# A change to a kernel

A Trainium2 kernel in raw Bass. Each change is traced through the code before it is run; then its result is given, and at the end why.

## The inputs

From the reference program:

~~~python
D_MODEL = 1024
BATCH = 1
SEQ = 1024
DEPTH = 1
A_HEADS = 4
A_QK_DIM = 64
A_WIDTH = A_HEADS * 2 * A_QK_DIM
Q_BLOCK = 128
N_BUCKETS = 32
MAX_DISTANCE = 128
B_HEADS = 4
B_HEAD_DIM = 64
B_WIDTH = B_HEADS * B_HEAD_DIM
B_DECAY_LORA = 64
B_AAA_LORA = 64
B_GATE_LORA = 128
B_LNX_EPS = 64e-5
C_GROUPS = 4
C_GROUP_DIM = 64
C_WIDTH = C_GROUPS * C_GROUP_DIM
CHUNK = 128
A_COLS = 3 * A_WIDTH
B_COLS = 3 * B_WIDTH + B_DECAY_LORA + B_AAA_LORA + B_GATE_LORA
C_COLS = 2 * C_WIDTH
IN_COLS = A_COLS + B_COLS + C_COLS
MIX_WIDTH = A_WIDTH + B_WIDTH + C_WIDTH
N_EXPERTS = 64
TOP_K = 8
N_GROUPS = 8
TOPK_GROUPS = 4
EXPERTS_PER_GROUP = N_EXPERTS // N_GROUPS
D_EXPERT = 256
D_SHARED = 256
ROUTED_SCALE = 2.5
EXPERT_BLOCK = 256
RMS_EPS = 1e-6
kernel_name = 'hybrid_diffattn_rwkv7_gmlp_moe_block'
~~~

The reference program's inputs, by name, type and shape:

~~~text
x: float32 [1, 1024, 1024]
c: float32 [1, 1024]
w_ada: float32 [1, 1024, 6144]
b_ada: float32 [1, 6144]
norm_pre_mix: float32 [1, 1024]
norm_post_mix: float32 [1, 1024]
norm_pre_ffn: float32 [1, 1024]
norm_post_ffn: float32 [1, 1024]
w_in: float32 [1, 1024, 3072]
w_out: float32 [1, 1024, 1024]
rel_bias_table: float32 [32, 4]
diff_lambda: float32 [1, 4, 64]
diff_subln: float32 [1, 128]
rwkv_mu: float32 [1, 1024]
rwkv_w0: float32 [1, 256]
rwkv_w2: float32 [1, 64, 256]
rwkv_a0: float32 [1, 256]
rwkv_a2: float32 [1, 64, 256]
rwkv_g2: float32 [1, 128, 256]
rwkv_k_k: float32 [1, 256]
rwkv_k_a: float32 [1, 256]
rwkv_r_k: float32 [1, 4, 64]
rwkv_lnx_g: float32 [1, 256]
rwkv_lnx_b: float32 [1, 256]
gmlp_ln_g: float32 [1, 256]
gmlp_ln_b: float32 [1, 256]
gmlp_w_s: float32 [1, 4, 128, 128]
gmlp_b_s: float32 [1, 4, 128]
router_w: float32 [1, 1024, 64]
router_bias: float32 [1, 64]
exp_w1: float32 [1, 64, 1024, 256]
exp_w3: float32 [1, 64, 1024, 256]
exp_w2: float32 [1, 64, 256, 1024]
shared_w1: float32 [1, 1024, 256]
shared_w3: float32 [1, 1024, 256]
shared_w2: float32 [1, 256, 1024]
~~~

## The kernel

This version passes the check below. Parts that the changes do not touch are left out, as marked.

~~~python
import concourse.bass as bass
from concourse import mybir
from contextlib import ExitStack
import math
import numpy as np
F32 = mybir.dt.float32
F32R = mybir.dt.float32r
ALU = mybir.AluOpType
ACT = mybir.ActivationFunctionType
AX = mybir.AxisListType
P = 128
D = 1024
S = 1024
NT = S // P
KC = D // P
BANK = 512
# ... lines 17 to 33 left out
        self.eng, self.sem, self.n = eng, sem, 0
# ... lines 35 to 42 left out
def project(nc, io, dr, keep):
# ... lines 44 to 50 left out
    with ExitStack() as ctx:
        sb = lambda n, s, dt=F32: ctx.enter_context(nc.sbuf_tensor(n, s, dt))
        spent = keep["spent"]
        def sem(n):
            spent.append(ctx.enter_context(nc.semaphore(n)))
            return spent[-1]
        hT = [sb(f"hT_{n}", [P, KC, S], F32R) for n in ("high", "low")]
# ... lines 58 to 72 left out
        bank = [ctx.enter_context(nc.psum_tensor(f"pbank{n}", [P, BANK], F32)) for n in range(8)]
# ... lines 74 to 81 left out
        ident, upper, eps = keep["ident"], keep["upper"], keep["eps"]
# ... lines 83 to 112 left out
        pieces = [slice(2 * i, 2 * i + 2) for i in range(4)]
        block = ctx.enter_context(nc.Block())
        @block.sync
        def _(sp):
            rows = lambda name: io[name][0].rearrange("(n p) -> n p", p=P)
            for at, name, n in ((0, "b_ada", 48), (48, "norm_pre_mix", 8), (56, "norm_post_mix", 8), (64, "norm_pre_ffn", 8),
                                (72, "norm_post_ffn", 8), (80, "c", 8)):
                sp.dma_start(stack[at:at + n, :], rows(name)).then_inc(stack_in, 16)
# ... lines 121 to 125 left out
            def load_group(g):
                for i, k in enumerate(pieces):
                    sp.dma_start(w_raw[g % 2][:, k, :], w_view[:, k, COLS[g]:COLS[g] + BANK]).then_inc(w_in[g % 2][i], 16)
# ... lines 129 to 136 left out
            def store_pb(u):
                sp.wait_ge(proj_read, u + 1)
                g, t = u // UNITS, u % UNITS
                sp.dma_start(dr["pb"][t * P + 1:(t + 1) * P + 1, (g - PB0) * BANK:(g - PB0 + 1) * BANK], pb[u % 2][:]).then_inc(pb_out[u % 2], 16)
# ... lines 141 to 170 left out
            sp.dma_start(mix_mu[:], io["rwkv_mu"][0:1, :].partition_broadcast(P)).then_inc(mu_in, 16)
# ... lines 172 to 176 left out
            sp.dma_start(dr["rows"][0, HALF:].rearrange("(n p) -> n p", p=P), modT[:]).then_inc(rows_out, 16)
# ... lines 178 to 200 left out
        def _(act):
# ... lines 202 to 205 left out
            def split(g, i):
                act.wait_ge(w_in[g % 2][i], g // 2 * 16 + 16)
                act.copy(w_high[g % 2][:, pieces[i], :], w_raw[g % 2][:, pieces[i], :]).then_inc(high_done, 1)
            for b in range(2):
# ... lines 210 to 215 left out
                for k in range(KC):
# ... lines 217 to 220 left out
                    act.activation(hT[0][:, k, b * BANK:(b + 1) * BANK], at[:], ACT.Identity, scale=col, bias=add).then_inc(hT_high, 1)
# ... lines 222 to 227 left out
            def evacuate(u):
# ... lines 229 to 231 left out
                if g == Z:
                    act.copy(z[:, n, :], src[:]).then_inc(proj_read, 1)
                elif g in (PB0, PB1):
                    if u >= PB0 * UNITS + 2:
                        act.wait_ge(pb_out[u % 2], 16 * ((u - PB0 * UNITS) // 2))
                    act.copy(pb[u % 2][:], src[:]).then_inc(proj_read, 1)
                elif g == V:
                    act.copy(keep["v"][:, n, :], src[:]).then_inc(proj_read, 1)
                else:
# ... lines 241 to 247 left out
                    else:
                        act.copy(dst, src[:]).then_inc(proj_read, 1)
# ... lines 250 to 266 left out
        def _(dve):
# ... lines 268 to 299 left out
            def low(g, i):
                dve.wait_ge(high_done, g * 4 + i + 1)
                tt(w_low[g % 2][:, pieces[i], :], w_raw[g % 2][:, pieces[i], :], w_high[g % 2][:, pieces[i], :], ALU.subtract).then_inc(low_done, 1)
            for b in range(2):
                if b:
                    normalize_x(b)
                for k in range(KC):
# ... lines 307 to 314 left out
                    tt(hT[1][:, k, s], whole, hT[0][:, k, s], ALU.subtract).then_inc(hT_low, 1)
# ... lines 316 to 373 left out
            def bias_of(h):
                dve.wait_ge(bias_mm, h + 1)
                step.then(dve.tensor_copy(st[:, 0:1], ps_s[:, 0:1]))
                ts(bias_rows[:, h, :], ps_s[:, 0:3 * P], st[:, 0:1], None, ALU.subtract).then_inc(bias_rows_ready, 1)
# ... lines 378 to 403 left out
        def _(pe):
            mm = pe.matmul
            pe.wait_ge(stack_in, 16 * 6)
            pe.transpose(ps_m[:, 0:88], stack[:], ident[0:88, 0:88]).then_inc(stack_T, 1)
# ... lines 408 to 425 left out
            PASSES = ((0, 0), (0, 1), (1, 0))
            for u in range(6 * UNITS):
# ... lines 428 to 469 left out
                if u == 5 * UNITS + 3:
                    pe.wait_ge(mod_ready, 2)
                    pe.transpose(ps_m[0:4 * KC, P:2 * P], mod[:], ident[:]).then_inc(mod_T, 1)
# ... lines 473 to 483 left out
def attend(nc, io, dr, keep):
    with ExitStack() as ctx:
        sb = lambda n, s: ctx.enter_context(nc.sbuf_tensor(n, s, F32))
        cleared, keep["spent"] = keep["spent"], []
        spent = keep["spent"]
        def sem(n):
            spent.append(ctx.enter_context(nc.semaphore(n)))
            return spent[-1]
        ident, qT, kT, v, bias = keep["ident"], keep["qT"], keep["kT"], keep["v"], keep["bias"]
# ... lines 493 to 496 left out
        aT = [sb(f"attnT{b}", [P, (NT, NT // 2)[b], P]) for b in range(2)]
# ... lines 498 to 521 left out
        def _(sp):
            sp.dma_start(lp[:], io["diff_lambda"].rearrange("l a b -> l (a b)").partition_broadcast(P)).then_inc(consts_in, 16)
            sp.dma_start(gain[:], io["diff_subln"][0:1, :].partition_broadcast(P)).then_inc(consts_in, 16)
# ... lines 525 to 534 left out
        def _(act):
# ... lines 536 to 546 left out
            def copy_half(i, x):
# ... lines 548 to 551 left out
                act.copy(aT[i % 2][:, a:z, :], ps_t[:, 0:(z - a) * P].rearrange("p (a n) -> p a n", n=P)).then_inc(t_read, 1)
# ... lines 553 to 659 left out
SUB = P // 2
# ... lines 661 to 674 left out
def rwkv_constants(nc, io, dr, keep, sp):
    pr = lambda n: io[n][0:1, :].partition_broadcast(P)
    k = keep["rwkv"]
    for dst, src in ((k["wa0"][:, 0:BW], pr("rwkv_w0")), (k["wa0"][:, BW:], pr("rwkv_a0")),
                     (k["k_k"][:], pr("rwkv_k_k")), (k["k_a"][:], pr("rwkv_k_a")),
                     (k["r_k"][:], io["rwkv_r_k"].rearrange("l a b -> l (a b)").partition_broadcast(P)),
# ... lines 681 to 685 left out
def rwkv(nc, io, dr, keep):
    HALF = math.exp(-0.5)
    with ExitStack() as ctx:
        sb = lambda n, s: ctx.enter_context(nc.sbuf_tensor(n, s, F32))
        cleared, keep["spent"] = keep["spent"], []
        spent = keep["spent"]
        def sem(n):
            spent.append(ctx.enter_context(nc.semaphore(n)))
            return spent[-1]
        bank = [ctx.enter_context(nc.psum_tensor(f"bank{n}", [P, BANK], F32)) for n in range(8)]
        ident = keep["ident"]
# ... lines 697 to 727 left out
        half = lambda h: slice(64 * (h % 2), 64 * (h % 2) + 64)
# ... lines 729 to 739 left out
        at_mm = lambda c, k, e: (c * 7 + k) * 2 + e + 1
# ... lines 741 to 797 left out
        def _(act):
# ... lines 799 to 804 left out
            def copy_pow(c, k, e):
                dst = (pow2, pow4, pow8, None, pow2, pow4)[k]
                act.wait_ge(inv_mm, at_mm(c, k, e))
                if k in (2, 5):
                    q = act.copy(dst[:, e, 0], copies(e)[:, 0:2 * SUB].rearrange("p (h n) -> p h n", h=2))
                else:
                    q = act.copy(dst[:, e], copies(e)[:, 0:4 * SUB].rearrange("p (a h n) -> p a h n", a=2, h=2))
                if k == 4:
                    q = act.copy(rhs_half(chunk[c % 2], e), rhs_sums(e))
                q.then_inc(inv_copy, 1)
            def copy_taT(c):
                act.wait_ge(ta_mm, c + 1)
                act.copy(chunk[c % 2].taT[:], pair(bank[7][:, 2 * P:4 * P])).then_inc(taT_ready, 1)
# ... lines 818 to 830 left out
            def copy_ops(c):
                w = chunk[c % 2]
                act.wait_ge(ops_mm, c + 1)
                act.copy(arT_of[c % 3][:], bank[4][:].rearrange("p (a b n) -> p a b n", a=2, b=2))
                act.copy(w.bkT[:], bank[5][:].rearrange("p (a b n) -> p a b n", a=2, b=2)).then_inc(opsT_ready, 1)
            def copy_y(c):
# ... lines 837 to 839 left out
                act.copy(chunk[c % 2].ys[:], bank[7][:, 0:BW]).then_inc(y_copy, 1)
# ... lines 841 to 848 left out
            def new_state(c, u):
# ... lines 850 to 854 left out
                for e in range(2):
                    q = act.copy(new[half(e), :, e, :], Sx[(i + 1) % 2][half(e)])
# ... lines 857 to 862 left out
            def lr_sigmoid(c):
                act.wait_ge(lr_args, c + 1)
                act.copy(chunk[c % 2].lr[:, 0:64], mixed[c][:, 3 * BW + 64:3 * BW + 128])
                sigmoid(chunk[c % 2].lr[:, 64:256], lr_sig)
            def copy_lrT(c):
                act.wait_ge(lr_mm, c + 1)
                act.copy(chunk[c % 2].lrT[:], bank[6][:, 0:2 * P]).then_inc(lrT_ready, 1)
            def copy_gate(c):
# ... lines 871 to 873 left out
                act.copy(gate[c % 6][:], bank[7][:, 0:BW]).then_inc(g_ready, 1)
            def copy_X(c):
# ... lines 876 to 878 left out
                act.copy(chunk[c % 2].rhs[:, 1, :], bank[7][:, BW:2 * BW]).then_inc(X_ready, 1)
# ... lines 880 to 937 left out
        def _(dve):
# ... lines 939 to 948 left out
            def add(c, k, e):
                w = chunk[c % 2]
                dst, src = (w.inv[:, heads(e), :], sums(e)) if k < 4 else (rhs_half(w, e), rhs_sums(e))
                dve.wait_ge(inv_mm, at_mm(c, k, e))
# ... lines 953 to 959 left out
            def lr_values(c):
                w = chunk[c % 2]
                dve.wait_ge(lr_sig, c + 1)
                stt(w.lr[:, 64:128], w.lr[:, 64:128], 2.0, one[:].to_broadcast([P, 64]), ALU.mult, ALU.subtract).then_inc(lr_ready, 1)
# ... lines 964 to 1114 left out
        def _(pe):
# ... lines 1116 to 1178 left out
            def transpose_ta(c):
# ... lines 1180 to 1185 left out
                for a in range(2):
                    q = pe.transpose(bank[7][:, (2 + a) * P:(3 + a) * P], w.rhs[:, 0, a * P:(a + 1) * P], ident[:])
# ... lines 1188 to 1198 left out
            def state(c, u):
                w, ops = chunk[c % 2], operands_of[c % 3]
                pe.wait_ge(U_ready, 2 * c + u + 1)
                for a in range(2):
                    o = [bank[6][half(e), 2 * P + a * BD:2 * P + (a + 1) * BD] for e in range(2)]
# ... lines 1204 to 1224 left out
            def transpose_ops(c):
                w, ops = chunk[c % 2], operands_of[c % 3]
                pe.wait_ge(operands, c + 1)
                for a in range(2):
                    for x in range(2):
                        o = slice((2 * a + x) * P, (2 * a + x + 1) * P)
                        src = w.rhs[:, 0, a * P:(a + 1) * P] if x == 0 else ops[:, 0, a * P:(a + 1) * P]
                        pe.transpose(bank[4][:, o], src, ident[:])
                        q = pe.transpose(bank[5][:, o], ops[:, 1 + x, a * P:(a + 1) * P], ident[:])
                q.then_inc(ops_mm, 1)
            def grams(c):
                w = chunk[c % 2]
                pe.wait_ge(opsT_ready, c + 1)
                for a in range(2):
                    for x in range(2):
                        at = (2 * a + x) * P
                        for u in range(2):
                            for e in range(2):
                                q = mm(bank[4 + e][sub(u), at:at + P], w.bkT[half(e), a, x, sub(u)], arT_of[c % 3][half(e), a, :, sub(u)], start=True, stop=True)
                q.then_inc(gram_mm, 1)
            def A(c):
                w = chunk[c % 2]
                pe.wait_ge(masked, c + 1)
                for a in range(2):
                    for u in range(2):
                        for e in range(2):
                            q = mm(bank[4 + e][sub(u), a * SUB:(a + 1) * SUB], arT_of[c % 3][half(e), a, 0, sub(u)], w.bkT[half(e), a, 0, sub(u)], start=True, stop=True)
# ... lines 1252 to 1263 left out
            def transpose_lr(c):
# ... lines 1265 to 1270 left out
                for n in range(2):
                    q = pe.transpose(bank[6][:, n * P:(n + 1) * P], w.lr[:, n * P:(n + 1) * P], ident[:])
# ... lines 1273 to 1329 left out
E, F, TOP_K, NG, TOPK_GROUPS = 64, 256, 8, 8, 4
EG = E // NG
FC = F // P
ROUTED_SCALE = 2.5
BLOCKS = E + (S * TOP_K - E) // P
NB = BLOCKS + 6
# ... lines 1336 to 1342 stand in the diff
    def __init__(self, sb, bank, j):
        f = lambda n, *s: sb(f"{n}{j}", [P, *s])
        self.t0, self.t1, self.p0, self.p1 = bank[4 * j:4 * j + 4]
        self.ym, self.x, self.x2, self.h2, self.ysh = (f(n, D) for n in ("ymix_tile", "x_in", "x2_tile", "h2_tile", "y_shared"))
        self.yT, self.h2T = f("ymixT", KC, P), f("h2T", KC, P)
        self.sq = f("squares", D)
# ... lines 1349 to 1354 left out
        self.dest = sb(f"list_dest{j}", [P, TOP_K], mybir.dt.int32)
        self.sg, self.acts, self.aT = f("sh_sig", F), f("sh_act", F), f("sh_actT", FC, P)
def norm_route(nc, io, dr, keep):
    with ExitStack() as ctx:
        sb = lambda n, s, dt=F32: ctx.enter_context(nc.sbuf_tensor(n, s, dt))
        sem = lambda n: ctx.enter_context(nc.semaphore(n))
# ... lines 1361 to 1366 stand in the diff
        e_bias = sb("router_bias", [P, E])
        ones, strict, before = sb("ones", [P, P]), sb("strict", [P, P]), sb("group_before", [P, NG, NG])
        ids, list_at = sb("ids", [P, NT]), sb("list_at", [P, E])
        lane = [RouteLane(sb, bank, 0)]
        assert nc.sbuf_base + 3 * D * 4 == YMIX_AT
        lane.append(RouteLane(sb, bank, 1))
# ... lines 1373 to 1377 left out
        ps_a, ps_b, ps_c = lane[0].t0, lane[0].t1, lane[1].t0
# ... lines 1379 to 1392 left out
        row_of = lambda n: dr["rows"][:, n * D:(n + 1) * D].partition_broadcast(P)
        kp = lambda x: x.rearrange("(k p) n -> p k n", p=P)
        rows = lambda t: slice(t * P, (t + 1) * P)
# ... lines 1396 to 1398 left out
        def _(sp):
            load_y = lambda t: sp.dma_start(lane[t % 2].ym[:], dr["ymix"][rows(t), :]).then_inc(ym_in[t % 2], 16)
            load_x = lambda t: sp.dma_start(lane[t % 2].x[:], io["x"][0][rows(t), :]).then_inc(x_in[t % 2], 16)
            for t in range(2):
                load_x(t)
            for dst, src in ((post[:], row_of(2)), (scale[:], row_of(4)), (shift[:], row_of(3)),
                             (e_bias[:], io["router_bias"][0:1, :].partition_broadcast(P)),
                             (ones[:], io["c_ones"]), (strict[:], io["c_strict"]), (before[:], io["c_before"]),
                             (ids[:], io["c_ids"]), (list_at[:], io["c_list_at"].partition_broadcast(P)),
                             (thr[:], io["c_thresholds"]), (iota_b[:], io["c_iota_b"].partition_broadcast(P)),
# ... lines 1409 to 1424 left out
            for r in range(-1, NT + 2):
# ... lines 1426 to 1428 left out
                if r + 1 < NT:
                    t = r + 1
                    sp.wait_ge(x2_done, t + 1)
                    sp.dma_start(dr["x2"][rows(t), :], lane[t % 2].x2[:]).then_inc(x2_out[t % 2], 16)
# ... lines 1433 to 1435 left out
                    sp.dma_start(dr["h2"][rows(t), 0:D], lane[t % 2].h2[:]).then_inc(h2_out[t % 2], 16)
                if r >= 2:
                    t = r - 2
                    sp.wait_ge(ysh_done, 2 * t + 2)
                    sp.dma_start(dr["acc"][rows(t), :], lane[t % 2].ysh[:]).then_inc(acc_out[t % 2], 16)
# ... lines 1441 to 1444 left out
        def _(pool):
# ... lines 1446 to 1450 left out
            for t in range(NT):
                w = lane[t % 2]
                pool.wait_ge(pos_done, t + 1)
                pool.dma_start(dr["h2"][rows(t), D:], w.wt[:]).then_inc(W_out[t % 2], 16)
                for n in range(TOP_K):
                    pool.indirect_dma_start(flat, bass.IndirectOffsetOnAxis(ap=w.dest[:, n:n + 1], axis=0), ids[:, t:t + 1], None).then_inc(lists_out[t % 2], 16)
# ... lines 1457 to 1459 left out
            pool.indirect_dma_start(list_rows[:], None, dr["lists"], bass.IndirectOffsetOnAxis(ap=row[:], axis=0)).then_inc(rows_in, 16)
# ... lines 1461 to 1464 left out
            for n in range(3):
                pool.wait_ge(idx_ready, n + 1)
                pool.indirect_dma_start(keep["xg"][n][:], None, dr["h2"], bass.IndirectOffsetOnAxis(ap=idx[n][:], axis=0),
                                         bounds_check=S - 1, oob_is_err=False).then_inc(keep["xg_in"][n], 16)
        @block.scalar
        def _(act):
# ... lines 1471 to 1473 left out
            def y_copy(t):
# ... lines 1475 to 1478 left out
                act.copy(w.yT[:, 0:4, :], k4(w.t0[:]))
                act.copy(w.yT[:, 4:8, :], k4(w.t1[:])).then_inc(yT_done, 1)
            def y_norm(t):
                w = lane[t % 2]
                act.wait_ge(proj_mm, t + 1)
                act.activation(w.sq[:, 0:BANK], w.p0[:], ACT.Square, accum_out=w.st[:, 0:1])
                act.activation(w.sq[:, BANK:], w.p1[:], ACT.Square, accum_out=w.st[:, 1:2]).then_inc(sq_done, 1)
# ... lines 1486 to 1494 left out
            def h_copy(t):
# ... lines 1496 to 1499 left out
                act.copy(w.h2T[:, 0:4, :], k4(w.t0[:]))
                act.copy(w.h2T[:, 4:8, :], k4(w.t1[:])).then_inc(h2T_done, 1)
            def shared_sig(t):
                w = lane[t % 2]
                act.wait_ge(arg_done, t + 1)
                step.then(act.activation(w.sg[:], w.sg[:], ACT.Exp, scale=-1.0))
                step.then(act.activation(w.sg[:], w.sg[:], ACT.Ln, bias=ones[:, 0:1]))
                act.activation(w.sg[:], w.sg[:], ACT.Exp, scale=-1.0).then_inc(sig_done, 1)
# ... lines 1508 to 1511 left out
            def shared_out(t):
# ... lines 1513 to 1517 left out
                for n, src in enumerate((w.p0, w.p1)):
                    act.wait_ge(down_mm, 2 * t + n + 1)
                    act.copy(w.ysh[:, n * BANK:(n + 1) * BANK], src[:]).then_inc(ysh_done, 1)
# ... lines 1521 to 1538 left out
        def _(dve):
# ... lines 1540 to 1543 left out
            def x_rows(t):
# ... lines 1545 to 1552 left out
                stt(w.x2[:, 0:BANK], w.p0[:], w.st[:, 4:5], post[:, 0:BANK], ALU.mult, ALU.mult)
                stt(w.x2[:, BANK:], w.p1[:], w.st[:, 4:5], post[:, BANK:], ALU.mult, ALU.mult).then_inc(xn_done, 1)
# ... lines 1555 to 1567 left out
            def shared_arg(t):
                w = lane[t % 2]
                dve.wait_ge(up_mm, t + 1)
                ts(w.sg[:], w.p1[:, 0:F], -80.0, None, ALU.max).then_inc(arg_done, 1)
            def shared_act(t):
# ... lines 1573 to 1576 left out
                step.then(tt(w.sg[:], w.sg[:], w.p1[:, 0:F], ALU.mult))
                tt(w.acts[:], w.sg[:], w.p1[:, F:2 * F], ALU.mult).then_inc(act_done, 1)
            def copy_act(t):
# ... lines 1580 to 1583 left out
                dve.tensor_copy(w.aT[:], w.p0[:, F:2 * F].rearrange("p (k n) -> p k n", k=FC)).then_inc(aT_done, 1)
# ... lines 1585 to 1631 left out
            def block_counts():
                dve.wait_ge(sched_mm, 1)
                step.then(dve.tensor_copy(cnt[:], ps_a[0:E, 0:1]))
# ... lines 1635 to 1641 left out
            def block_rows():
                dve.wait_ge(sched_mm, 3)
                step.then(stt(row_f[:], ps_b[:, 2 * E:2 * E + 1], float(LISTS), iota_c[:], ALU.mult, ALU.add))
                step.then(tt(row_f[:], row_f[:], ps_b[:, 2 * E + 1:2 * E + 2], ALU.subtract))
                ts(row[:], row_f[:], float(E * LISTS), None, ALU.min).then_inc(row_ready, 1)
                e_raw, slot = (ps_a[:, n * NB:(n + 1) * NB] for n in range(2))
                ts(tab[0:1, 0, :], e_raw[0:1, :], E - 1.0, None, ALU.min)
                dve.tensor_copy(tab[0:1, 1, :], slot[0:1, :])
                dve.tensor_copy(tab[0:1, 2, 0:E], ps_b[0:1, E:2 * E])
                ts(tab[0:1, 3, 0:E], ps_b[0:1, E:2 * E], 4.0, None, ALU.mult)
# ... lines 1652 to 1685 left out
        def _(pe):
            mm = pe.matmul
            def transpose_y(t):
# ... lines 1689 to 1695 left out
                for k in range(KC):
                    q = pe.transpose((w.t0, w.t1)[k // 4][:, (k % 4) * P:(k % 4 + 1) * P], w.ym[:, k * P:(k + 1) * P], ident[:])
                q.then_inc(yT_mm, 1)
            def project(t):
# ... lines 1700 to 1703 left out
                for n in range(2):
                    if t >= 4:
                        pe.wait_ge(ysh_done, 2 * (t - 4) + n + 1)
                    for k in range(KC):
                        q = mm((w.p0, w.p1)[n][:], w.yT[:, k, :], w_out[:, k, n * BANK:(n + 1) * BANK], start=(k == 0), stop=(k == KC - 1))
                q.then_inc(proj_mm, 1)
            def up(t, half):
                w = lane[t % 2]
                if half == 0:
# ... lines 1713 to 1716 left out
                for k in range(half * KC // 2, (half + 1) * KC // 2):
                    q = mm(w.p1[:].rearrange("p (a n) -> p a n", a=2), w.h2T[:, k, :], ws13[:, :, k, :], start=(k == 0), stop=(k == KC - 1))
                if half:
                    q.then_inc(up_mm, 1)
            def transpose_h(t):
# ... lines 1722 to 1728 left out
                for k in range(KC):
                    q = pe.transpose((w.t0, w.t1)[k // 4][:, (k % 4) * P:(k % 4 + 1) * P], w.h2[:, k * P:(k + 1) * P], ident[:])
# ... lines 1731 to 1745 left out
            def transpose_act(t):
                w = lane[t % 2]
                pe.wait_ge(act_done, t + 1)
                for k in range(FC):
                    q = pe.transpose(w.p0[:, F + k * P:F + (k + 1) * P], w.acts[:, k * P:(k + 1) * P], ident[:])
                q.then_inc(aT_mm, 1)
            def down(t):
                w = lane[t % 2]
                pe.wait_ge(aT_done, t + 1)
                for n in range(2):
                    for k in range(FC):
                        q = mm((w.p0, w.p1)[n][:], w.aT[:, k, :], ws2[:, k, n * BANK:(n + 1) * BANK], start=(k == 0), stop=(k == FC - 1))
# ... lines 1758 to 1761 left out
            for r in range(NT + 2):
# ... lines 1763 to 1773 left out
                if r == NT:
                    pe.wait_ge(pos_done, NT)
                    mm(ps_a[0:E, 0:1], seen[:], ones[:, 0:1], start=True, stop=True).then_inc(sched_mm, 1)
                if r == NT + 1:
                    pe.wait_ge(sched_ends, 1)
                    mm(ps_b[:, E:2 * E], nbc[:], upper[0:E, 0:E], start=True, stop=True)
                    mm(ps_a[:, 0:NB], ones[0:E, :], ind[:], start=True, stop=True)
                    mm(ps_b[:, 2 * E:2 * E + 1], ind[:, 0:P], ones[0:E, 0:1], start=True, stop=True)
                    mm(ps_b[:, 2 * E + 1:2 * E + 2], ind[:, 0:P], nblk[:], start=True, stop=True)
                    mm(ps_a[:, NB:2 * NB], slot_step[:], ind[:], start=True, stop=True).then_inc(sched_mm, 1)
# ... lines 1784 to 1791 left out
                if r == NT + 1:
                    pe.wait_ge(rows_in, 16)
                    pe.transpose(ps_c[:, 0:P], list_rows[:], ident[:]).then_inc(rows_T, 1)
# ... lines 1795 to 1801 left out
def experts(nc, io, dr, keep):
    I32 = mybir.dt.int32
    DE = D + E
    with ExitStack() as ctx:
        sb = lambda n, s, dt=F32: ctx.enter_context(nc.sbuf_tensor(n, s, dt))
        sem = lambda n: ctx.enter_context(nc.semaphore(n))
        pt = lambda n: ctx.enter_context(nc.psum_tensor(n, [P, BANK], F32))
        ident, tab, lists = keep["ident"], keep["tab"], keep["list_ids"]
        raw = keep["w_experts"]
        w13 = raw[:, :, 0:2 * KC * F].rearrange("p s (a k f) -> p s a k f", a=2, k=KC)
        w2 = raw[:, :, 2 * KC * F:].rearrange("p s (k d) -> p s k d", k=FC)
        w13_s = [[sb(f"w13_{n}{j}", [P, 2, KC, F], F32R) for n in ("high", "low")] for j in range(2)]
# ... lines 1814 to 1832 stand in the diff
                             "at_mm", "aT_ready", "dn_mm", "y_ready", "e_y_out", "e_y_free"))
        TURNS = (BLOCKS + 3) // 4
        block = ctx.enter_context(nc.Block())
        def n_blocks(eng):
            return eng.value_load(tab[0:1, 2, E - 1:E], min_val=E, max_val=BLOCKS)
        def entry(eng, which, n, hi):
            return eng.value_load(tab[0:1, which, bass.ds(n, 1)], min_val=0, max_val=hi)
        @block.sync
        def _(sp):
            def load(e, s, turn, after):
                if after is not None:
                    sp.wait_ge(w_low, sp.value_load(tab[0:1, 3, bass.ds(after, 1)], min_val=4, max_val=4 * BLOCKS))
                if after is not None or s >= PREFETCHED:
                    load_up(sp, io, keep, e, s)
                if after is not None or s:
                    before = (s - 1) % SLOTS
                    sp.wait_ge(w2_in[before], turn * 32 + (32 if s else 0))
                    sp.sem_inc(w2_ready, 1)
                if after is not None:
                    sp.wait_ge(dn_mm, sp.value_load(tab[0:1, 2, bass.ds(after, 1)], min_val=1, max_val=BLOCKS) + 1)
                if after is not None or s >= PREFETCHED:
                    load_down(sp, io, keep, e, s)
                sp.wait_ge(w13_in[s], turn * 128 + 128)
                sp.sem_inc(w13_ready, 1)
            for s in range(SLOTS):
                load(s, s, 0, None)
            with sp.Fori(1, E // SLOTS) as i:
                for s in range(SLOTS):
# ... lines 1861 to 1871 stand in the diff
            pool.sem_inc(y_free, 1)
            def gather(n, j):
                pool.wait_ge(idx_ready, n + 1)
                pool.sem_inc(held, 1)
                pool.indirect_dma_start(xg[j][:], None, dr["h2"], bass.IndirectOffsetOnAxis(ap=idx[j][:], axis=0),
                                         bounds_check=S - 1, oob_is_err=False).then_inc(xg_in[j], 16)
            for j in range(2):
                pool.wait_ge(acc_out[j], 8 * NT)
            with pool.Fori(0, TURNS) as i:
                with pool.If(nb > i * 4):
                    for j in range(4):
# ... lines 1883 to 1891 left out
                        pool.indirect_dma_start(dr["acc"], bass.IndirectOffsetOnAxis(ap=sidx[j % 2][:], axis=0), y[j % 2][:], None,
                                                bounds_check=S - 1, oob_is_err=False, compute_op=ALU.add).then_inc(y_out, 16)
            pool.wait_ge(y_out, (nb + 3) // 4 * 64)
        @block.scalar
        def _(act):
            nb = n_blocks(act)
            act.sem_inc(y_ready, 1)
            def x_copy(n):
# ... lines 1900 to 1928 stand in the diff
                        act.copy(y[j % 2][:, BANK:], ps_y[1][:]).then_inc(y_ready, 1)
        @block.vector
        def _(dve):
            step = Steps(dve, dve_step)
# ... lines 1933 to 1944 stand in the diff
                dve.tensor_tensor(xT[1][:, 4:8, :], ps_x[1][:].rearrange("p (k n) -> p k n", k=4), xT[0][:, 4:8, :], ALU.subtract).then_inc(x_low, 1)
                dve.tensor_copy(wslot[j][:], xg[j][:, bass.ds(entry(dve, 0, n, E - 1) + D, 1)]).then_inc(xw_ready, 1)
# ... lines 1947 to 1956 stand in the diff
                with dve.If(nb > i * 4):
                    for j in range(4):
# ... lines 1959 to 1970 stand in the diff
        @block.tensor
        def _(pe):
            nb = n_blocks(pe)
            pe.sem_inc(dn_mm, 1)
            def x_transpose(n, j, turn):
                pe.wait_ge(xg_in[j], turn * 16 + 16)
                for k in range(KC):
                    q = pe.transpose(ps_x[k // 4][:, (k % 4) * P:(k % 4 + 1) * P], xg[j][:, 0:D].rearrange("p (c k) -> p k c", k=KC)[:, k, :], ident[:])
                q.then_inc(x_mm, 1)
            def up(n, par):
                pe.wait_ge(w_low, n * 4 + 4)
                pe.wait_ge(x_low, n + 1)
                for k in range(KC):
                    for m, (a, z) in enumerate(PASSES):
                        q = pe.matmul(ps_h[:].rearrange("p (a n) -> p a n", a=2), xT[a][:, k, :], w13_s[par][z][:, :, k, :],
                                      start=(k == 0 and m == 0), stop=(k == KC - 1 and m == 2))
                q.then_inc(up_mm, 1)
            x_transpose(0, 0, 0)
            up(0, 0)
            x_transpose(1, 1, 0)
            with pe.Fori(0, TURNS) as i:
                with pe.If(nb > i * 4):
                    for j in range(4):
# ... lines 1994 to 2000 stand in the diff
                        e, w = entry(pe, 0, b, E - 1), entry(pe, 1, b, SLOTS - 1)
                        pe.wait_ge(w2_ready, e + 1)
# ... lines 2003 to 2011 stand in the diff
    for which, name in enumerate(("exp_w1", "exp_w3")):
        view = io[name][0].rearrange("e (p k) f -> e p k f", p=P)[bass.ds(e, 1)].squeeze(0)
        for quarter in range(4):
            k = slice(quarter * KC // 4, (quarter + 1) * KC // 4)
            eng.dma_start(w13[:, which, k], view[:, k, :]).then_inc(keep["w13_in"][s], 16)
def load_down(eng, io, keep, e, s):
    w2 = keep["w_experts"][:, s, 2 * KC * F:].rearrange("p (k d) -> p k d", k=FC)
    view = io["exp_w2"][0].rearrange("e (p k) d -> e p k d", p=P)[bass.ds(e, 1)].squeeze(0)
    for half in range(FC):
        eng.dma_start(w2[:, half], view[:, half, :]).then_inc(keep["w2_in"][s], 16)
def finish(nc, io, dr, keep, out):
    with ExitStack() as ctx:
        sb = lambda n, s: ctx.enter_context(nc.sbuf_tensor(n, s, F32))
        sem = lambda n: ctx.enter_context(nc.semaphore(n))
        post = keep["post2"]
# ... lines 2027 to 2051 left out
        def _(dve):
            step = Steps(dve, dve_step)
            dve.wait_ge(keep["post_in"], 16)
# ... lines 2055 to 2064 left out
def constants():
# ... lines 2066 to 2071 left out
    half = s // SUB == t // SUB
    sub = lambda x: x[:, 0:SUB] | x[:, SUB:P]
    block = s // 16 == t // 16
    masks = [lower & block, half & lower & ~block, upper & block, s == t]
    return {
# ... lines 2077 to 2079 left out
        "c_mask4": f(np.stack([sub(half & x) for x in (upper, s <= t, upper, s <= t)], 1)),
        "c_masks": f(np.stack([sub(x) for x in masks], 1)),
        "c_cum": f(-math.exp(-0.5) * (half & (s <= t))),
# ... lines 2083 to 2087 left out
        "c_slot_step": f(np.broadcast_to([[(e + 1) % SLOTS - e % SLOTS] for e in range(E)], (E, P))),
# ... lines 2089 to 2096 left out
def build(nc, io, out, dr):
    with ExitStack() as ctx:
        sb = lambda n, s: ctx.enter_context(nc.sbuf_tensor(n, s, F32))
        keep = {"spent": [], "ident": sb("ident", [P, P]), "upper": sb("upper", [P, P]), "eps": sb("eps", [P, 4])}
        consts_in = ctx.enter_context(nc.semaphore("masks_in"))
        eps_done = ctx.enter_context(nc.semaphore("eps_done"))
        with nc.Block() as block:
            @block.sync
            def _(sp):
                sp.dma_start(keep["ident"][:], io["c_ident"]).then_inc(consts_in, 16)
# ... lines 2107 to 2114 left out
        with ExitStack() as qkv:
            for n, s in (("qT", [P, AH, S]), ("kT", [P, AH, S]), ("v", [P, NT, AW])):
                keep[n] = qkv.enter_context(nc.sbuf_tensor(n, s, F32))
            keep["bias"] = nc.alloc_sbuf_tensor_at("bias", [P, AH, 2 * P], F32, offset=BIAS_AT)
            project(nc, io, dr, keep)
            keep["rwkv_in"] = ctx.enter_context(nc.semaphore("rwkv_in"))
            at, keep["rwkv"] = RWKV_AT, {}
            for n, s in (("wa0", [P, 2 * BW]), ("k_k", [P, BW]), ("k_a", [P, BW]), ("r_k", [P, BW]), ("lnx_g", [P, BW]),
                         ("lnx_b", [P, BW]), ("wa2", [P, 2 * BW]), ("g2", [P, BW]), ("mask4", [P, 4, SUB]), ("masks", [P, 4, SUB]), ("cum_m", [P, P]),
                         ("halves_m", [P, 2])):
                keep["rwkv"][n] = nc.alloc_sbuf_tensor_at(n, s, F32, offset=at)
                at += 4 * math.prod(s[1:])
            keep["mixed"] = [nc.alloc_sbuf_tensor_at(f"p_mixed{j}", [P, B_COLS], F32, offset=MIXED_AT + j * B_COLS * 4) for j in range(NT)]
# ... lines 2128 to 2130 left out
        keep["tab"] = ctx.enter_context(nc.sbuf_tensor("tab", [1, 4, NB], mybir.dt.int32))
        keep["ym_in"] = [ctx.enter_context(nc.semaphore(f"ymix_in{j}")) for j in range(2)]
        keep["ymix_first"] = [nc.alloc_sbuf_tensor_at(f"ymix_first{j}", [P, D], F32, offset=YMIX_AT + j * D * 4) for j in range(2)]
        keep["idx_ready"] = ctx.enter_context(nc.semaphore("idx_ready"))
        keep["idx"] = [ctx.enter_context(nc.sbuf_tensor(f"idx{j}", [P, 1], mybir.dt.int32)) for j in range(4)]
        keep["xg_in"], keep["acc_out"] = ([ctx.enter_context(nc.semaphore(f"{n}{j}")) for j in range(m)] for n, m in (("xg_in", 4), ("acc_out", 2)))
        keep["xg"] = [nc.alloc_sbuf_tensor_at(f"gathered{j}", [P, D + E], F32, offset=XG_AT + j * (D + E) * 4) for j in range(4)]
        for n in ("w13_in", "w2_in"):
# ... lines 2139 to 2151 stand in the diff
DUMP = ["rows", "pb", "ymix", "x2", "h2", "acc", "out_x"]
_INS = ['x', 'c', 'w_ada', 'b_ada', 'norm_pre_mix', 'norm_post_mix', 'norm_pre_ffn', 'norm_post_ffn',
        'w_in', 'w_out', 'rel_bias_table', 'diff_lambda', 'diff_subln', 'rwkv_mu', 'rwkv_w0', 'rwkv_w2', 'rwkv_a0', 'rwkv_a2',
        'rwkv_g2', 'rwkv_k_k', 'rwkv_k_a', 'rwkv_r_k', 'rwkv_lnx_g', 'rwkv_lnx_b', 'gmlp_ln_g', 'gmlp_ln_b', 'gmlp_w_s', 'gmlp_b_s',
        'router_w', 'router_bias', 'exp_w1', 'exp_w3', 'exp_w2', 'shared_w1', 'shared_w3', 'shared_w2']
def kernel(**inputs):
# ... lines 2158 to 2161 left out
    for name, a in [(n, np.ascontiguousarray(inputs[n])) for n in _INS] + list(constants().items()):
        arrays[f"in_{name}"] = a
        io[name] = nc.dram_tensor(f"in_{name}", a.shape, mybir.dt.from_np(a.dtype), kind="ExternalInput").ap()
    out = nc.dram_tensor("out_x", (1, S, D), F32, kind="ExternalOutput").ap()
    dr = {
        "rows": nc.dram_tensor("rows", (1, 6 * D), F32).ap(),
        "pb": nc.dram_tensor("pb", (S + 1, B_COLS), F32).ap(),
        "mixed": nc.dram_tensor("mixed", (S, B_COLS), F32).ap(),
        "bias_by_dist": nc.dram_tensor("bias_by_dist", (AH, P, 3 * P), F32).ap(),
        "x2": nc.dram_tensor("x2", (S, D), F32).ap(),
        "h2": nc.dram_tensor("h2", (S + P, D + E), F32).ap(),
        "lists": nc.dram_tensor("lists", (E * LISTS + 1, P), F32).ap(),
        "acc": nc.dram_tensor("acc", (S + P, D), F32).ap(),
        "ymix": nc.dram_tensor("ymix", (S, D), F32).ap(),
# ... lines 2176 to 2179 left out
~~~

## The check

Each version is built for the chip and then run in the instruction-level simulator with its race detector on. The run must end, and the outputs must be finite and agree with the reference within bounds. A version can fail by a data race, a semaphore race, a deadlock, NaN or inf, wrong values, a read of memory that it has not written, or a refusal by the build. The simulator fills memory that was never written with NaN and refuses most reads of bytes that still belong to an earlier tile.

## Change 1, to the kernel above

~~~diff
--- before.py
+++ after.py
@@ -1336,7 +1336,7 @@
 SLOTS, PREFETCHED = 4, 2
 MIXED_AT = 111 * 1024
 YMIX_AT = 165504
-W_OUT_AT, RWKV_AT, BIAS_AT, XG_AT = 191 * 1024, 171 * 1024, 202 * 1024, 196 * 1024
+W_OUT_AT, RWKV_AT, BIAS_AT, XG_AT = 191 * 1024, 171 * 1024, 202 * 1024, 197 * 1024 - 64
 LISTS = S // P
 DROP = -3.0e38
 class RouteLane:
@@ -1361,6 +1361,7 @@
         cleared = keep["spent"]
         bank = [ctx.enter_context(nc.psum_tensor(f"rbank{n}", [P, BANK], F32)) for n in range(8)]
         ident, upper, w_out, seen, tab, lists = (keep[n] for n in ("ident", "upper", "w_out", "seen", "tab", "list_ids"))
+        sb("spare", [P, D])
         w_r = sb("router_w", [P, KC, E])
         ws13, ws2 = sb("shared_w13", [P, 2, KC, F]), sb("shared_w2", [P, FC, D])
         post, scale, shift = sb("post_scale", [P, D]), sb("scale2", [P, D]), sb("shift2", [P, D])
@@ -1814,19 +1815,25 @@
         wslot = [sb(f"slot_w{j}", [P, 1]) for j in range(4)]
         sidx = [sb(f"scatter_idx{j}", [P, 1], I32) for j in range(2)]
         y = [sb(f"y_rows{j}", [P, D]) for j in range(2)]
-        sg, acts, aT = sb("silu_g", [P, F]), sb("act", [P, F]), sb("actT", [P, FC, P])
+        sg, aT = sb("act", [P, F]), sb("actT", [P, P])
+        aT_s = [sb(f"actT_{n}", [P, P], F32R) for n in ("high", "low")]
+        w2_low = sb("w2_low", [P, 2, BANK], F32R)
+        w2_high = [sb("w2_high0", [P, BANK], F32R)]
         assert nc.sbuf_base <= XG_AT
         sb("gathered", [P, (XG_AT - nc.sbuf_base) // 4 + 4 * DE])
         idx, xg, acc_out = keep["idx"], keep["xg"], keep["acc_out"]
         xT = [sb(f"xT_{n}", [P, KC, P], F32R) for n in ("high", "low")]
+        w2_high.append(sb("w2_high1", [P, BANK], F32R))
+        w2_s = [[w2_high[n][:], w2_low[:, n]] for n in range(2)]
         PASSES = ((0, 0), (0, 1), (1, 0))
         PIECES = [(which, slice(half * KC // 2, (half + 1) * KC // 2)) for which in range(2) for half in range(2)]
         ps_x, ps_y = [pt(f"ps_x{n}") for n in range(2)], [pt(f"ps_y{n}") for n in range(2)]
-        ps_h, ps_a = pt("ps_h"), pt("ps_a")
+        ps_h, ps_a = pt("ps_h"), [pt(f"ps_a{k}") for k in range(FC)]
         held = sem("held")
         w13_in, w2_in = keep["w13_in"], keep["w2_in"]
         w13_ready, w2_ready, dve_step = sem("w13_ready"), sem("w2_ready"), sem("e_dve_step")
         w_high, w_low, x_low = sem("w_high"), sem("w_low"), sem("x_low")
+        aT_high, d_high, d_low = sem("aT_high"), sem("w2_high"), sem("w2_low")
         xg_in, idx_ready = keep["xg_in"], keep["idx_ready"]
         x_mm, x_copied, xw_ready, up_mm, silu_done, act_ready, at_mm, aT_ready, dn_mm, y_ready, y_out, y_free = (
             sem(n) for n in ("x_mm", "x_copied", "xw_ready", "up_mm", "silu_done", "act_ready",
@@ -1861,11 +1868,12 @@
                     load(i * SLOTS + s, s, i, i * SLOTS + s - SLOTS)
             sp.wait_ge(w2_in[SLOTS - 1], E // SLOTS * 32)
             sp.sem_inc(w2_ready, 1)
-            sp.dma_start(keep["post2"][:], dr["rows"][:, 5 * D:6 * D].partition_broadcast(P)).then_inc(keep["post_in"], 16)
             for half in range(2):
                 sp.wait_ge(w_low, sp.value_load(tab[0:1, 3, E - SLOTS + 1 + half:E - SLOTS + 2 + half], min_val=4, max_val=4 * BLOCKS))
                 for t in range(4 * half, 4 * half + 4):
                     sp.dma_start(keep["x2"][half][:, t % 4, :], dr["x2"][t * P:(t + 1) * P, :]).then_inc(keep["x2_in"][half], 16)
+            sp.wait_ge(dn_mm, sp.value_load(tab[0:1, 2, E - SLOTS + 1:E - SLOTS + 2], min_val=1, max_val=BLOCKS) + 1)
+            sp.dma_start(keep["post2"][:], dr["rows"][:, 5 * D:6 * D].partition_broadcast(P)).then_inc(keep["post_in"], 16)
         @block.gpsimd
         def _(pool):
             nb = n_blocks(pool)
@@ -1900,29 +1908,39 @@
                 act.wait_ge(x_mm, n + 1)
                 act.copy(xT[0][:, 0:4, :], ps_x[0][:].rearrange("p (k n) -> p k n", k=4))
                 act.copy(xT[0][:, 4:8, :], ps_x[1][:].rearrange("p (k n) -> p k n", k=4)).then_inc(x_copied, 1)
-            def split(n, par):
+            def split(n, par, pieces):
                 e, w = entry(act, 0, n, E - 1), entry(act, 1, n, SLOTS - 1)
                 act.wait_ge(w13_ready, e + 1)
-                for which, k in PIECES:
+                for which, k in pieces:
                     act.copy(w13_s[par][0][:, which, k], w13[:, bass.ds(w, 1), which, k].squeeze(1)).then_inc(w_high, 1)
+            def down_operands(n):
+                act.wait_ge(at_mm, n + 1)
+                act.copy(aT_s[0][:], ps_a[1][:, 0:P]).then_inc(aT_high, 1)
+                e, w = entry(act, 0, n, E - 1), entry(act, 1, n, SLOTS - 1)
+                act.wait_ge(w2_ready, e + 1)
+                for half in range(2):
+                    act.copy(w2_s[half][0], w2[:, bass.ds(w, 1), 1, half * BANK:(half + 1) * BANK].squeeze(1)).then_inc(d_high, 1)
             def silu(n):
                 act.wait_ge(up_mm, n + 1)
                 act.activation(sg[:], ps_h[:, 0:F], ACT.Silu).then_inc(silu_done, 1)
             act.wait_ge(acc_out[0], 8 * NT)
-            split(0, 0)
+            split(0, 0, PIECES)
             x_copy(0)
             act.wait_ge(acc_out[1], 8 * NT)
-            split(1, 1)
+            split(1, 1, PIECES)
             silu(0)
             x_copy(1)
+            split(2, 0, PIECES[:2])
             with act.Fori(0, TURNS) as i:
                 with act.If(nb > i * 4):
                     for j in range(4):
                         b = i * 4 + j
-                        split(b + 2, j % 2)
+                        down_operands(b)
+                        split(b + 2, j % 2, PIECES[2:])
                         act.wait_ge(act_ready, b + 1)
                         silu(b + 1)
                         x_copy(b + 2)
+                        split(b + 3, (j + 1) % 2, PIECES[:2])
                         act.wait_ge(y_free, b + 1)
                         act.wait_ge(dn_mm, b + 2)
                         act.copy(y[j % 2][:, 0:BANK], ps_y[0][:])
@@ -1933,12 +1951,21 @@
             nb = n_blocks(dve)
             def index(n, j):
                 dve.tensor_copy(idx[j][:], lists[:, bass.ds(n, 1)]).then_inc(idx_ready, 1)
-            def split_rest(n, par):
+            def split_rest(n, par, pieces):
                 w = entry(dve, 1, n, SLOTS - 1)
-                for m, (which, k) in enumerate(PIECES):
+                for m in pieces:
+                    which, k = PIECES[m]
                     dve.wait_ge(w_high, n * 4 + m + 1)
                     dve.tensor_tensor(w13_s[par][1][:, which, k], w13[:, bass.ds(w, 1), which, k].squeeze(1),
                                       w13_s[par][0][:, which, k], ALU.subtract).then_inc(w_low, 1)
+            def down_rest(n):
+                w = entry(dve, 1, n, SLOTS - 1)
+                dve.wait_ge(aT_high, n + 1)
+                dve.tensor_tensor(aT_s[1][:], ps_a[1][:, 0:P], aT_s[0][:], ALU.subtract).then_inc(aT_ready, 1)
+                for half in range(2):
+                    dve.wait_ge(d_high, n * 2 + half + 1)
+                    dve.tensor_tensor(w2_s[half][1], w2[:, bass.ds(w, 1), 1, half * BANK:(half + 1) * BANK].squeeze(1), w2_s[half][0],
+                                      ALU.subtract).then_inc(d_low, 1)
             def x_rest(n, j):
                 dve.wait_ge(x_copied, n + 1)
                 dve.tensor_tensor(xT[1][:, 0:4, :], ps_x[0][:].rearrange("p (k n) -> p k n", k=4), xT[0][:, 0:4, :], ALU.subtract)
@@ -1947,10 +1974,10 @@
             def activate(n, j):
                 dve.wait_ge(silu_done, n + 1)
                 dve.wait_ge(xw_ready, n + 1)
-                dve.scalar_tensor_tensor(acts[:], sg[:], wslot[j][:], ps_h[:, F:2 * F], ALU.mult, ALU.mult).then_inc(act_ready, 1)
-            split_rest(0, 0)
+                dve.scalar_tensor_tensor(sg[:], sg[:], wslot[j][:], ps_h[:, F:2 * F], ALU.mult, ALU.mult).then_inc(act_ready, 1)
+            split_rest(0, 0, (0, 1, 2, 3))
             x_rest(0, 0)
-            split_rest(1, 1)
+            split_rest(1, 1, (0, 1, 2, 3))
             activate(0, 0)
             x_rest(1, 1)
             with dve.Fori(0, TURNS) as i:
@@ -1959,12 +1986,14 @@
                         b = i * 4 + j
                         dve.wait_ge(at_mm, b + 1)
                         dve.wait_ge(dn_mm, b + 1)
-                        dve.tensor_copy(aT[:], ps_a[:, 0:F].rearrange("p (k n) -> p k n", k=FC)).then_inc(aT_ready, 1)
+                        dve.tensor_copy(aT[:], ps_a[0][:, 0:P])
                         dve.wait_ge(y_free, b + 1)
                         dve.wait_ge(idx_ready, b + 1)
                         step.then(dve.tensor_copy(sidx[j % 2][:], idx[j][:]))
                         index(b + 4, j)
-                        split_rest(b + 2, j % 2)
+                        split_rest(b + 2, j % 2, (0, 1))
+                        down_rest(b)
+                        split_rest(b + 2, j % 2, (2, 3))
                         activate(b + 1, (j + 1) % 4)
                         x_rest(b + 2, (j + 2) % 4)
                     step.restart()
@@ -1994,7 +2023,7 @@
                         b = i * 4 + j
                         pe.wait_ge(act_ready, b + 1)
                         for k in range(FC):
-                            q = pe.transpose(ps_a[:, k * P:(k + 1) * P], acts[:].rearrange("p (c k) -> p k c", k=FC)[:, k, :], ident[:])
+                            q = pe.transpose(ps_a[k][:, 0:P], sg[:].rearrange("p (c k) -> p k c", k=FC)[:, k, :], ident[:])
                         q.then_inc(at_mm, 1)
                         up(b + 1, (j + 1) % 2)
                         x_transpose(b + 2, (j + 2) % 4, i + (j + 2) // 4)
@@ -2003,9 +2032,11 @@
                         pe.wait_ge(aT_ready, b + 1)
                         pe.wait_ge(y_ready, b + 1)
                         for n in range(2):
-                            for k in range(FC):
-                                q = pe.matmul(ps_y[n][:], aT[:, k, :], w2[:, bass.ds(w, 1), k, n * BANK:(n + 1) * BANK].squeeze(1),
-                                              start=(k == 0), stop=(k == FC - 1))
+                            pe.matmul(ps_y[n][:], aT[:], w2[:, bass.ds(w, 1), 0, n * BANK:(n + 1) * BANK].squeeze(1), start=True, stop=False)
+                        for n in range(2):
+                            pe.wait_ge(d_low, b * 2 + n + 1)
+                            for m, (a, z) in enumerate(PASSES):
+                                q = pe.matmul(ps_y[n][:], aT_s[a][:], w2_s[n][z], start=False, stop=(m == 2))
                         q.then_inc(dn_mm, 1)
 def load_up(eng, io, keep, e, s):
     w13 = keep["w_experts"][:, s, 0:2 * KC * F].rearrange("p (a k f) -> p a k f", a=2, k=KC)
@@ -2139,13 +2170,13 @@
             keep[n] = [ctx.enter_context(nc.semaphore(f"{n}{s}")) for s in range(SLOTS)]
         keep["w_out"] = nc.alloc_sbuf_tensor_at("w_out", [P, KC, D], F32, offset=W_OUT_AT)
         rwkv(nc, io, dr, keep)
-        keep["post2"] = sb("post2", [P, D])
         keep["post_in"], keep["x2_in"] = ctx.enter_context(nc.semaphore("post_in")), [ctx.enter_context(nc.semaphore(f"x2_kept_in{n}")) for n in range(2)]
         slots_at = (nc.sbuf_base + 31) // 32 * 32
         keep["w_experts"] = nc.alloc_sbuf_tensor_at("w_experts", [P, SLOTS, 3 * KC * F], F32, offset=slots_at)
         with nc.sbuf_tensor("w_prefetched", [P, PREFETCHED, 3 * KC * F], F32):
             norm_route(nc, io, dr, keep)
         with nc.sbuf_tensor("w_slots", [P, SLOTS, 3 * KC * F], F32):
+            keep["post2"] = nc.alloc_sbuf_tensor_at("post2", [P, D], F32, offset=slots_at + (3 * KC + 2 * KC) * F * 4)
             keep["x2"] = [nc.alloc_sbuf_tensor_at(f"x2_kept{half}", [P, 4, D], F32, offset=slots_at + (1 + half) * 3 * KC * F * 4) for half in range(2)]
             experts(nc, io, dr, keep)
             finish(nc, io, dr, keep, out)
~~~

### Trace

1. Hunks in order.
- `XG_AT` moves from 200704 to 201664.
- `norm_route` gains `sb("spare", [P, D])`.
- `experts`: `acts` is dropped, with `sg` named "act". `aT` shrinks to [P,P]. `aT_s`, `w2_low` and `w2_high` are new. `ps_a` becomes two banks. Semaphores `aT_high`, `d_high`, `d_low` are new.
- SP: the `post2` load moves last, behind a `dn_mm` wait.
- ACT: `split` takes pieces; `down_operands` is new.
- DVE: `split_rest` takes pieces; `down_rest` is new; `activate` works in place.
- PE: transposes go into `ps_a[k]`; down is one F32 matmul plus three F32R passes per bank.
- `build`: `post2` is aliased into the slots.

2. Space above XG_AT. Four `xg` take 4·1088·4 = 17408, ending at 219072. `xT` adds 8192 for 227264, and `w2_high1` adds 2048 for 229312. The active partition is 229376 bytes. The Trainium skill's SBUF page deducts 16 KiB of descriptor scratch, but the earlier layout already ended at 226304, beyond that deduction. The new end is 64 bytes inside 224 KiB.

3. Space below XG_AT. Removed: `post2` 4096, `acts` 1024, old `sg` 1024, old `aT` 1024, totalling 7168. Added: `sg` 1024, `aT` 512, `aT_s` 1024, `w2_low` 4096, `w2_high0` 2048, totalling 8704. Net growth is 1536 against 960 more room, so 576 bytes of earlier slack are needed. Some allocations in lines left out enter the base. The assert tests it; no printed sum shows a failure.

4. `assert nc.sbuf_base + 3 * D * 4 == YMIX_AT`: is it still true? Removing `post2` lowers the base by 4096 and `spare` restores 4096 before lane 0. 4096 is a multiple of 32, so the rounding of `slots_at` is unaffected. It holds. `spare` is never accessed.

5. Early gathers in `norm_route` land at 201664 to 214720. `w_out` spans 195584 to 228352, so they stay in the same tensor's bytes as before, after the same waits. In `experts`, the filler named "gathered" still covers them.

6. `post2` address: slots_at + 40·256·4 = slots_at + 40960. A slot is 24576 bytes, so this is slot 1 plus 16384, the k=0 half of its w2. `x2[0]` occupies slot 1 bytes 0 to 16383, with no overlap. The last user of slot 1 is expert 61. The load waits for `dn_mm` at cum(61)+1; with the initial increment, that means all downs through expert 61 finished. Do padded blocks touch slot 1? Their slot is the sum of `slot_step` over 64 ended experts, 64 % 4 = 0. They read slot 0. `finish` waits on `post_in` for 16. Ordered.

7. Split counts. ACT before the loop: 4 + 4 + 2 = 10 `w_high`. Trip b=0: pieces 2,3 of block 2 give 12, then pieces 0,1 of block 3 give 14. DVE awaits 9,10 and then 11,12 for block 2, then 13 onward for block 3. The order matches `n * 4 + m + 1`. `w_low` after trip b is 4(b+3), as before. Last trip b=127: b+3 = 130, below NB = 133.

8. Does the early `split(b + 3, (j + 1) % 2, ...)` overwrite operands of `up(b+1)`? It follows `silu(b+1)`, which waited `up_mm` ≥ b+2, when `up(b+1)` is complete. That matmul itself waited for DVE's remainder through `w_low`. At the start, `split(2,0)` follows `silu(0)`. The second half of block b+2 follows silu(b) from the previous trip. DVE's low writes follow `at_mm` b+1, whose transposes come after `up(b)`; the skill states that matmuls complete in program order. Closed.

9. Can the early split deadlock against SP? Worst case is one block per expert: block b+3 has expert e+3, whose load waits `dn_mm` ≥ cum(e−1)+1 ≤ b+1 and `w_low` ≤ 4b. Down(b−1) needs `y_ready` ≥ b, from ACT's trip b−2, and `d_low` up to 2b, fed by ACT's trip b−1. All are already issued. `w2_ready` for e comes inside load(e+1) after only `w_low` ≥ 4·cum(e−3) and `w2_in`. For b=0, the four initial loads serve blocks 0 to 3. No cycle.

10. In-place `sg`: may `silu(b+1)` overwrite it while PE transposes block b? PE order is transposes(b), then `up(b+1)`. Silu waits that up's `up_mm`, so the transposes have completed. ACT also waited `act_ready` b+1, covering DVE's write. The multiply reads each element where it writes it. Closed.

11. PSUM. Seven banks: `ps_x` 2, `ps_y` 2, `ps_h`, `ps_a` 2. DVE copies `ps_a[0]` while ACT may copy `ps_a[1]`; these are different banks. DVE reads `ps_a[1]` only after `aT_high` ≥ b+1. PE's next transposes wait `act_ready` b+2, raised by DVE's `activate(b+1)` after both its reads, while ACT's read is covered through `aT_high`. No collision.

12. Operand reuse. ACT rewrites `aT_s[0]` and `w2_high` at trip b after `act.wait_ge(dn_mm, b + 2)` of trip b−1, that is dn_mm ≥ b+1, so down(b−1) is done. DVE writes `aT`, `aT_s[1]` and `w2_low` after its own wait `dn_mm` ≥ b+1. The `aT` copy lost its increment; `aT_ready` now fires on a later DVE instruction in a strict FIFO engine, and the pipeline flush between DVE operations orders their completion. `x_rest` signals two writes with one increment likewise. A further `step.then` stands between.

13. w2 readers: ACT waits `w2_ready` ≥ e+1 and then reads the slot. DVE reads after `d_high` ≥ 2b+half+1, which carries that wait. PE waits `d_low` ≥ 2b+n+1 before each bank's passes. `load_down` waits `dn_mm`, which follows all three readers. `d_high` and `d_low` each gain 2 per trip; at b=5 the waits are 11 and 12 against twelve produced.

14. Values. w2's k=0 part multiplies `aT` from `ps_a[0]`, and k=1 uses high·high, high·low, low·high from `ps_a[1]`. Each `ps_y[n]` opens with `start=True` once, closes on m=2, and the two groups lie in separate banks. F32R operands are written by ACT and DVE as F32R, [P,128] against [P,512], one bank. Dropping low·low is a tiny error, as in `up`.

15. Added names: the semaphore "w2_low" shares a string with an SBUF tensor. The skill does not say whether that matters, and no printed line refuses it. The new semaphores are three.

16. Forecast: every new access found is ordered. The riskiest is the in-place `sg`, closed by silu's `act.wait_ge(up_mm, n + 1)`, with `post2` next, closed by the `dn_mm` wait. The remaining doubt is space: 64 bytes at the top and an assert whose sum cannot be formed. A pass is expected.

Verdict before the run: it passes the check (chance of passing: 83 in 100).

### Result

The version passed the check. It also gave the right result on a Trainium2 chip.

## Why change 1 passed

A near version failed with a data race:

~~~text
PsumBankConflict: PSUM bank conflict (core 0): DVE READ(ps_a) and the earlier Activation READ(ps_a) both use PSUM bank 5, partitions 0-31, and nothing orders them: the earlier instruction is Activation instruction #854 and engine DVE is only synchronized with Activation instructions through #851.
Prior Instruction I-10565 : ACT TensorCopy wait:S[at_mm]>=1 out=[dt.float32r@actT_high_set:[[128, 128], [1, 128]]] in=[dt.float32@ps_a_set+128:[[512, 128], [1, 128]]]  update:S[aT_high]++1
Current Instruction I-11319 : DVE TensorCopy wait:S[dn_mm]>=R[DVE_tmp_11315] out=[dt.float32@actT_set:[[128, 128], [1, 128]]] in=[dt.float32@ps_a_set:[[512, 128], [1, 128]]] 
~~~

From that version to this one (the hunks that bear on the fault; 2 others are left out):

~~~diff
--- before.py
+++ after.py
@@ -1829,5 +1829,5 @@
         PIECES = [(which, slice(half * KC // 2, (half + 1) * KC // 2)) for which in range(2) for half in range(2)]
         ps_x, ps_y = [pt(f"ps_x{n}") for n in range(2)], [pt(f"ps_y{n}") for n in range(2)]
-        ps_h, ps_a = pt("ps_h"), pt("ps_a")
+        ps_h, ps_a = pt("ps_h"), [pt(f"ps_a{k}") for k in range(FC)]
         held = sem("held")
         w13_in, w2_in = keep["w13_in"], keep["w2_in"]
@@ -1916,5 +1916,5 @@
             def down_operands(n):
                 act.wait_ge(at_mm, n + 1)
-                act.copy(aT_s[0][:], ps_a[:, P:2 * P]).then_inc(aT_high, 1)
+                act.copy(aT_s[0][:], ps_a[1][:, 0:P]).then_inc(aT_high, 1)
                 e, w = entry(act, 0, n, E - 1), entry(act, 1, n, SLOTS - 1)
                 act.wait_ge(w2_ready, e + 1)
@@ -1963,5 +1962,5 @@
                 w = entry(dve, 1, n, SLOTS - 1)
                 dve.wait_ge(aT_high, n + 1)
-                dve.tensor_tensor(aT_s[1][:], ps_a[:, P:2 * P], aT_s[0][:], ALU.subtract).then_inc(aT_ready, 1)
+                dve.tensor_tensor(aT_s[1][:], ps_a[1][:, 0:P], aT_s[0][:], ALU.subtract).then_inc(aT_ready, 1)
                 for half in range(2):
                     dve.wait_ge(d_high, n * 2 + half + 1)
@@ -1988,5 +1987,5 @@
                         dve.wait_ge(at_mm, b + 1)
                         dve.wait_ge(dn_mm, b + 1)
-                        dve.tensor_copy(aT[:], ps_a[:, 0:P])
+                        dve.tensor_copy(aT[:], ps_a[0][:, 0:P])
                         dve.wait_ge(y_free, b + 1)
                         dve.wait_ge(idx_ready, b + 1)
@@ -2025,5 +2024,5 @@
                         pe.wait_ge(act_ready, b + 1)
                         for k in range(FC):
-                            q = pe.transpose(ps_a[:, k * P:(k + 1) * P], sg[:].rearrange("p (c k) -> p k c", k=FC)[:, k, :], ident[:])
+                            q = pe.transpose(ps_a[k][:, 0:P], sg[:].rearrange("p (c k) -> p k c", k=FC)[:, k, :], ident[:])
                         q.then_inc(at_mm, 1)
                         up(b + 1, (j + 1) % 2)
~~~

The easiest place to break is `ps_a`. After `at_mm`, `act.copy(aT_s[0][:], ps_a[1][:, 0:P])` on ACT and `dve.tensor_copy(aT[:], ps_a[0][:, 0:P])` on DVE may run together. DVE's `at_mm` and `dn_mm` waits order it after PE work, not after ACT's copy for the same block. `[pt(f"ps_a{k}") for k in range(FC)]` gives the two halves separate banks, so that freedom is harmless.

The near version had a single `pt("ps_a")`. ACT #854 read columns `P:2 * P` and DVE read `0:P`, both in bank 5, with DVE synchronized with ACT only through #851. The message applies the rule to two reads of disjoint columns, and the Trainium skill's PSUM page states the same rule per bank and quadrant, reads against reads included. The printed hunks add no wait between the two copies; the bank split removes the conflict.

Within bank `ps_a[1]`, `dve.wait_ge(aT_high, n + 1)` orders DVE's subtraction after ACT's copy. PE's next transposes wait for `act_ready`, which `activate(b + 1)` raises after both DVE reads. The in-place `sg` is kept by `up_mm`, and `post2` by the late `dn_mm` wait.

The trace in hindsight. The forecast was right, and step 11 decided it: separate banks for the concurrent copies, `aT_high` for the shared one. Its count of seven banks holds.

Step 12 is false in "the pipeline flush between DVE operations orders their completion": the VectorE page calls that flush a start-to-start gap, not a data-visibility fence. The intervening `step.then` rests on the left-out body of `Steps`.

Step 16 ranks the in-place `sg` as riskiest; the near run shows the `ps_a` bank sharing as the place that broke.

Step 3 left the assert open, needing 576 bytes of slack (1536 less 960). The pass settles that, the 64-byte margin at the top of step 2, and the shared name "w2_low" of step 15.

To carry over. When a change lets ACT and DVE each read part of a PSUM tile, check whether both parts lie in one bank and quadrant; disjoint columns and two reads do not excuse a missing order between the engines.
